# Staging the dot products of the gate-table loop on the Vector engine, with the handshakes around it

A Trainium2 kernel in raw Bass, reviewed for correctness before it was run.

## The reference

~~~python
import math, functools
import jax, jax.numpy as jnp
from jax import lax
import numpy as np
D_MODEL = 1024
BATCH = 1
SEQ = 1024
DEPTH = 1
N_META = 16
MIX_WIDTH = D_MODEL
MIX_A = MIX_WIDTH // 2
MIX_B = MIX_WIDTH - MIX_A
N_POOL_GROUPS = 4
POOL_GROUP_DIM = MIX_A // N_POOL_GROUPS
POOL_WINDOWS = (2, 4, 8, 16)
N_CONV_HEADS = 8
CONV_WIDTH = 3
MIX_IN = MIX_A + 3 * MIX_B
N_PEER_HEADS = 8
N_KEYS = 128
N_EXPERTS = N_KEYS * N_KEYS
D_QUERY = 256
D_QUERY_HALF = D_QUERY // 2
PEER_TOPK = 16
TOKEN_BLOCK = 128
EPS = 1e-6
kernel_name = "hymba_pool_shortconv_peer_layer"
def rmsnorm(x, g):
    xf = x.astype(jnp.float32)
    y = xf * lax.rsqrt(jnp.mean(xf * xf, axis=-1, keepdims=True) + EPS)
    return (y * g.astype(jnp.float32)).astype(x.dtype)
def causal_pool_minus_self(u, window):
    L = u.shape[1]
    uf = u.astype(jnp.float32)
    c = jnp.cumsum(uf, axis=1)
    c_shift = jnp.pad(c, ((0, 0), (window, 0), (0, 0)))[:, :L]
    count = jnp.minimum(jnp.arange(1, L + 1), window).astype(jnp.float32)
    mean = (c - c_shift) / count[None, :, None]
    return (mean - uf).astype(u.dtype)
def pool_mixer(a, pool_w, pool_scale):
    B, L, _ = a.shape
    groups = a.reshape(B, L, N_POOL_GROUPS, POOL_GROUP_DIM)
    pooled = jnp.stack([causal_pool_minus_self(groups[:, :, g], POOL_WINDOWS[g])
                        for g in range(N_POOL_GROUPS)], axis=2)
    y = jnp.einsum('blgc,gcd->blgd', pooled, pool_w)
    return y.reshape(B, L, MIX_A) * pool_scale
def short_conv_mixer(b_gate, c_gate, val, conv_w):
    u = c_gate * val
    L = u.shape[1]
    up = jnp.pad(u, ((0, 0), (CONV_WIDTH - 1, 0), (0, 0)))
    conv = up[:, 0:L] * conv_w[0]
    for k in range(1, CONV_WIDTH):
        conv = conv + up[:, k:k + L] * conv_w[k]
    return b_gate * conv
def peer_retrieve(xn, w_query, sub_keys):
    T = xn.shape[0]
    q = (xn @ w_query).reshape(T, N_PEER_HEADS, 2, D_QUERY_HALF)
    s = jnp.einsum('thpc,hpkc->thpk', q.astype(jnp.float32), sub_keys.astype(jnp.float32))
    s1, i1 = lax.top_k(s[:, :, 0], PEER_TOPK)
    s2, i2 = lax.top_k(s[:, :, 1], PEER_TOPK)
    cand_s = (s1[..., :, None] + s2[..., None, :]).reshape(T, N_PEER_HEADS, PEER_TOPK * PEER_TOPK)
    cand_i = (i1[..., :, None] * N_KEYS + i2[..., None, :]).reshape(T, N_PEER_HEADS, PEER_TOPK * PEER_TOPK)
    top_s, pos = lax.top_k(cand_s, PEER_TOPK)
    idx = jnp.take_along_axis(cand_i, pos, axis=-1)
    gates = jax.nn.softmax(top_s, axis=-1)
    return idx, gates
def peer_experts(xn, idx, gates, expert_u, expert_v):
    T, D = xn.shape
    HK = N_PEER_HEADS * PEER_TOPK
    pad = (-T) % TOKEN_BLOCK
    xb = jnp.pad(xn, ((0, pad), (0, 0))).reshape(-1, TOKEN_BLOCK, D)
    ib = jnp.pad(idx.reshape(T, HK), ((0, pad), (0, 0))).reshape(-1, TOKEN_BLOCK, HK)
    gb = jnp.pad(gates.reshape(T, HK), ((0, pad), (0, 0))).reshape(-1, TOKEN_BLOCK, HK)
    def block(args):
        xblk, iblk, gblk = args
        u = expert_u[iblk]
        v = expert_v[iblk]
        act = jax.nn.gelu(jnp.einsum('tkd,td->tk', u, xblk).astype(jnp.float32), approximate=False)
        return jnp.einsum('tk,tkd->td', (gblk * act).astype(v.dtype), v)
    out = lax.map(block, (xb, ib, gb))
    return out.reshape(-1, D)[:T].astype(xn.dtype)
def setup_inputs(seed: int = 0) -> dict:
    key = jax.random.key(seed)
    ks = jax.random.split(key, 16)
    f32 = jnp.float32
    nrm = lambda k, shape, scale: jax.random.normal(k, shape, f32) * scale
    gain = lambda k, shape: 1.0 + 0.02 * jax.random.normal(k, shape, f32)
    return {
        "x": jax.random.normal(ks[0], (BATCH, SEQ, D_MODEL), f32),
        "meta_tokens": nrm(ks[1], (N_META, D_MODEL), 1.0),
        "norm_mix_g": gain(ks[2], (DEPTH, D_MODEL)),
        "w_in": nrm(ks[3], (DEPTH, D_MODEL, MIX_IN), D_MODEL ** -0.5),
        "pool_w": nrm(ks[4], (DEPTH, N_POOL_GROUPS, POOL_GROUP_DIM, POOL_GROUP_DIM), POOL_GROUP_DIM ** -0.5),
        "pool_scale": 1.0 + 0.1 * jax.random.normal(ks[5], (DEPTH, MIX_A), f32),
        "conv_w": nrm(ks[6], (DEPTH, CONV_WIDTH, MIX_B), CONV_WIDTH ** -0.5),
        "norm_a_g": gain(ks[7], (DEPTH, MIX_A)),
        "norm_b_g": gain(ks[8], (DEPTH, MIX_B)),
        "w_out": nrm(ks[9], (DEPTH, MIX_WIDTH, D_MODEL), MIX_WIDTH ** -0.5),
        "norm_ffn_g": gain(ks[10], (DEPTH, D_MODEL)),
        "w_query": nrm(ks[11], (DEPTH, D_MODEL, N_PEER_HEADS * D_QUERY), D_MODEL ** -0.5),
        "sub_keys": nrm(ks[12], (DEPTH, N_PEER_HEADS, 2, N_KEYS, D_QUERY_HALF), D_QUERY_HALF ** -0.5),
        "expert_u": nrm(ks[13], (DEPTH, N_EXPERTS, D_MODEL), D_MODEL ** -0.5),
        "expert_v": nrm(ks[14], (DEPTH, N_EXPERTS, D_MODEL), 0.5),
        "norm_final_g": gain(ks[15], (D_MODEL,)),
    }
def reference(x, meta_tokens, norm_mix_g, w_in, pool_w, pool_scale, conv_w, norm_a_g, norm_b_g,
              w_out, norm_ffn_g, w_query, sub_keys, expert_u, expert_v, norm_final_g):
    B = x.shape[0]
    meta = jnp.broadcast_to(meta_tokens.astype(x.dtype)[None], (B, N_META, D_MODEL))
    h = jnp.concatenate([meta, x], axis=1)
    for layer in range(DEPTH):
        xn = rmsnorm(h, norm_mix_g[layer])
        proj = xn @ w_in[layer]
        a = proj[..., :MIX_A]
        b_gate = proj[..., MIX_A:MIX_A + MIX_B]
        c_gate = proj[..., MIX_A + MIX_B:MIX_A + 2 * MIX_B]
        val = proj[..., MIX_A + 2 * MIX_B:]
        ya = rmsnorm(pool_mixer(a, pool_w[layer], pool_scale[layer]), norm_a_g[layer])
        yb = rmsnorm(short_conv_mixer(b_gate, c_gate, val, conv_w[layer]), norm_b_g[layer])
        h = h + jnp.concatenate([ya, yb], axis=-1) @ w_out[layer]
        if layer == DEPTH - 1:
            h = h[:, N_META:]
        Bh, Lh, _ = h.shape
        xf = rmsnorm(h, norm_ffn_g[layer]).reshape(Bh * Lh, D_MODEL)
        idx, gates = peer_retrieve(xf, w_query[layer], sub_keys[layer])
        h = h + peer_experts(xf, idx, gates, expert_u[layer], expert_v[layer]).reshape(Bh, Lh, D_MODEL)
    return rmsnorm(h, norm_final_g)
_drawn_inputs = setup_inputs
def setup_inputs(seed=0):
    import zlib
    import numpy as np
    out = dict(_drawn_inputs(seed))
    spreads = {}
    factors = {'meta_tokens': 2.734,
     'norm_a_g': 30.076,
     'norm_b_g': 31.472,
     'norm_final_g': 23.553,
     'norm_ffn_g': 16.868}
    for name, (base, spread) in spreads.items():
        noise = np.random.default_rng([zlib.crc32(name.encode()), seed]).standard_normal(out[name].shape)
        drawn = base * np.exp(spread * noise) if base else spread * noise
        out[name] = __import__('jax').numpy.asarray(drawn.astype(out[name].dtype))
    for name, factor in factors.items():
        out[name] = (out[name] * factor).astype(out[name].dtype)
    return out
~~~

## The kernel before

This version passed the check below.

Parts that the change does not touch are left out, as marked.

~~~python
import concourse.bass as bass
from concourse import mybir
from concourse.alu_op_type import AluOpType as ALU
from contextlib import ExitStack
import numpy as np
FP32 = mybir.dt.float32
U32 = mybir.dt.uint32
BF16 = mybir.dt.bfloat16
ACT = mybir.ActivationFunctionType
AX = mybir.AxisListType
P = 128
D = 1024
KD = D // P
SEQ, META = 1024, 16
HALVES = 2
HT = SEQ // HALVES
TT = HT // P
TILES = SEQ // P
COLS = HT + META
HB = COLS // 2
CT = 16
NG = 4
HEADS, KEYS, TOPK = 8, 128, 16
HP = 2 * HEADS
HK = HEADS * TOPK
SLOTW = 512
EPS = 1e-6
LOWEST = -3.0e38
DENSE_TILES = TT
BLOCKS = TILES - DENSE_TILES
RING = 8
GJ = 8
GROUPS = KEYS // GJ
TURNS = BLOCKS - 1
PER_TURN = GROUPS // TURNS
ITEMS = 2 * GJ * PER_TURN
LAST_ITEMS = 2 * GJ * (GROUPS - TURNS * PER_TURN)
SUMS = 2 * DENSE_TILES
assert SUMS == GJ
USLOTS = 4
HOTS = 8
HOTBUFS = 4
HOT_ROWS = HK * HOTS // HT
assert HOT_ROWS * HOTBUFS == RING
CHUNK = 32
def program(nc, hT, x, w_in, w_out, w_query, sub_keys, pool_w, small, rows_g, expert_u, expert_v, uT, out):
    h2_d = nc.dram_tensor("h2_scratch", (TILES, P, D), FP32, kind="Internal").ap()
    xf_d = nc.dram_tensor("xf_scratch", (TILES, P, D), FP32, kind="Internal").ap()
    s_d = nc.dram_tensor("score_scratch", (TILES, P, HP * KEYS), FP32, kind="Internal").ap()
    xfT_d = nc.dram_tensor("xfT_scratch", (HALVES, P, KD, HT), FP32, kind="Internal").ap()
    g_d = nc.dram_tensor("gate_tables", (GROUPS, P, HT * GJ), FP32, kind="Internal").ap()
# ... lines 52 to 56 left out
    NSTEP = len(steps)
    PAIRS = 4
# ... lines 59 to 66 left out
    LOADS = 10
    ctx = ExitStack()
    with ctx:
        def sb(name, shape, dt=FP32):
            return ctx.enter_context(nc.sbuf_tensor(name, shape, dt))
        def sem(name):
            return ctx.enter_context(nc.semaphore(name))
        arena = sb("arena", [P, 43008])
        views = {}
        def place(names):
# ... lines 77 to 89 left out
        place([("uslot", (USLOTS, D)), ("vrows", (GJ, D)), ("gtab", (HT * GJ,)), ("gated", (GJ, HT)),
               ("sums", (DENSE_TILES, D)), ("xfT", (KD, HT)), ("acts", (2, HT)), ("ring", (RING, D)), ("xf", (D,)),
               ("h2", (D,)), ("acc", (2, D)), ("junk32", (D,))])
        place([("before", (USLOTS * D + GJ * D + HT * GJ,)), ("hots", (HOTBUFS * 2 * HOTS * KEYS,))])
# ... lines 94 to 98 left out
        junk = views["junk32"].bitcast(BF16).rearrange("p (r d) -> p r d", r=2)
        hots = views["hots"].rearrange("p (c s t j) -> p c s t j", c=HOTBUFS, s=2, j=KEYS)
        tables = vrows.rearrange("p a b -> p (a b)").rearrange("p (c g t j) -> p c g t j", c=2, g=GROUPS, t=CHUNK)
        ranking = sb("ranking", [P, HP * KEYS])
        work = sb("work", [P, 4 * KEYS])
        col = sb("col", [P, 16])
        smalls = sb("smalls", [P, 32])
        g_final = sb("g_final", [P, D])
        ident = sb("ident", [P, P])
        ones = sb("ones", [P, P])
        iota = sb("iota", [P, KEYS])
        tops = sb("tops", [P, HP, TOPK])
        topi = sb("topi", [P, HP, TOPK], U32)
        best = sb("best", [P, HEADS, TOPK])
        pos = sb("pos", [P, HEADS, TOPK], U32)
        digit = sb("digit", [P, 2, 2, TOPK], U32)
        half_i = sb("half_i", [P, 2, HK])
        route = sb("route", [P, 3, DENSE_TILES, HK])
        routeT = sb("routeT", [P, 3, DENSE_TILES, P])
        keysT = routeT[:].rearrange("p m t k -> p m (t k)")
        gexp = sb("gexp", [P, HEADS, TOPK])
        gsum = sb("gsum", [P, 2, DENSE_TILES * HEADS])
        idx_u = sb("idx_u", [P, HK], U32)
        idx_now = sb("idx_now", [P, RING], U32)
        idx_v = sb("idx_v", [P, HK], U32)
        gates = sb("gates", [P, HK])
        dots = sb("dots", [P, HK])
        gelu = sb("gelu", [P, HK])
        weight = sb("weight", [P, HK])
        psum = ctx.enter_context(nc.psum_tensor("pairs", [P, PAIRS, 2 * HT], FP32))
        bank = [psum[:, n // 2, (n % 2) * HT:(n % 2 + 1) * HT] for n in range(8)]
        s_bank, o_bank, g_bank = bank[0:2], bank[2:6], bank[0:4]
        g_mix, pscale = smalls[:, 0:8], smalls[:, 8:12]
        convw = smalls[:, 12:24].rearrange("p (w c) -> p w c", w=3)
        g_ab = smalls[:, 24:32]
        eps = col[:, 0:1]
        const_in = sem("const_in")
        const_dve = sem("const_dve")
        const_pool = sem("const_pool")
        w_loaded = [sem(f"w_loaded{i}") for i in range(2)]
        w_used = sem("w_used")
        xT_loaded = sem("xT_loaded")
        xt_loaded = [sem(f"xt_loaded{i}") for i in range(2)]
        squares = sem("squares")
        pe_step = sem("pe_step")
        act_emptied = sem("act_emptied")
        dve_emptied = sem("dve_emptied")
        emptied = {"act": act_emptied, "dve": dve_emptied}
        std_ready = sem("std_ready")
        xn_ready = sem("xn_ready")
        pooled = sem("pooled")
        conv_done = sem("conv_done")
        y_ready = sem("y_ready")
        xf_ready = sem("xf_ready")
        kept = [sem(f"kept{i}") for i in range(2)]
        xfT_kept = sem("xfT_kept")
        scores_kept = sem("scores_kept")
        s_loaded = sem("s_loaded")
        s_used = sem("s_used")
        xf_in = sem("xf_in")
        h2_in = sem("h2_in")
        routed_u = sem("routed_u")
        routed_v = sem("routed_v")
        shifted = sem("shifted")
        exped = sem("exped")
        row_in = [sem(f"row_in{i}") for i in range(RING)]
        rows_used = sem("rows_used")
        pool_go = sem("pool_go")
        sp_go = sem("sp_go")
        act_go = sem("act_go")
        pe_go = sem("pe_go")
        dve_go = sem("dve_go")
        gelu_done = sem("gelu_done")
        h3_ready = sem("h3_ready")
        root_done = sem("root_done")
        out_ready = sem("out_ready")
        out_kept = sem("out_kept")
        mixers_done = sem("mixers_done")
        d_shifted = sem("d_shifted")
        d_exped = sem("d_exped")
        d_gates = sem("d_gates")
        turned = sem("turned")
        turned_out = sem("turned_out")
        hot_ready = sem("hot_ready")
        hot_gated = sem("hot_gated")
        table_full = sem("table_full")
        table_out = sem("table_out")
        table_kept = [sem(f"table_kept{i}") for i in range(2)]
        xfT_in = sem("xfT_in")
        u_in = [sem(f"u_in{i}") for i in range(USLOTS)]
        v_in = [sem(f"v_in{i}") for i in range(2)]
        g_in = sem("g_in")
        s_full = sem("s_full")
        act_ready = sem("act_ready")
        w_ready = sem("w_ready")
        o_full = sem("o_full")
        o_added = sem("o_added")
        d_h2_in = sem("d_h2_in")
        block = ctx.enter_context(nc.Block())
        @block.sync
        def _(sp):
# ... lines 200 to 204 left out
            with sp.Fori(0, HALVES) as h:
                sp.wait_ge(pe_step, h * NSTEP + 1)
                sp.sem_inc(sp_go, 1)
                sp.dma_start(xnT, hT[:, :, bass.ds(h * HT, COLS)]).then_inc(xT_loaded, 16)
                for n in range(LOADS):
                    if n == 6:
                        for t in range(TT):
                            sp.wait_ge(xf_ready, h * TT + t + 1)
                            sp.sem_inc(sp_go, 1)
                            row = bass.ds(h * TT + t, 1)
                            sp.dma_start(h2_d[row, :, :].rearrange("o p n -> (o p) n"), h2b[:, t % 2, :]).then_inc(kept[t % 2], 16)
                            sp.dma_start(xf_d[row, :, :].rearrange("o p n -> (o p) n"), xfb[:, t % 2, :]).then_inc(kept[t % 2], 16)
                        _, until = emptied_until(position["turn", TT - 1])
                        sp.wait_ge(act_emptied, (h + 1) * per_half["act"] + until)
                        sp.sem_inc(sp_go, 1)
                        sp.dma_start(xfT_d[bass.ds(h, 1), :, :, :].rearrange("o p k t -> (o p) k t"), xnT[:, :, 0:HT]).then_inc(xfT_kept, 16)
                    sp.wait_ge(w_used, h * LOADS + n + 1)
                    sp.sem_inc(sp_go, 1)
# ... lines 223 to 225 left out
                for t in range(TT):
                    _, until = emptied_until(position["score", 2 * t + 1])
                    sp.wait_ge(act_emptied, (h + 1) * per_half["act"] + until)
                    sp.sem_inc(sp_go, 1)
                    sp.dma_start(s_d[bass.ds(h * TT + t, 1), :, :].rearrange("o p n -> (o p) n"), scores[:]).then_inc(scores_kept, 16)
                sp.wait_ge(scores_kept, h * (16 * TT) + 16 * TT)
                sp.wait_ge(kept[0], h * 64 + 64)
# ... lines 233 to 236 left out
            def load_u(g, j):
                sp.wait_ge(s_full, g * GJ + j + 1)
                sp.sem_inc(sp_go, 1)
                sp.dma_start(uslot[:, j % USLOTS, :], uT[bass.ds(g * GJ + j, 1), :, :].rearrange("o p n -> (o p) n")).then_inc(u_in[j % USLOTS], 16)
            def load_v(g, half):
                sp.wait_ge(o_full, g * SUMS + 1)
                sp.sem_inc(sp_go, 1)
                n = GJ // 2
                sp.dma_start(vrows[:, half * n:(half + 1) * n, :].rearrange("p j d -> p (j d)"),
                             v_rows[:, bass.ds(g * (GJ * D) + half * (n * D), n * D)]).then_inc(v_in[half], 16)
            sp.dma_start(xfT, xfT_d[0, :, :, :]).then_inc(xfT_in, 16)
            for j in range(USLOTS):
                load_u(0, j)
            with sp.Fori(0, HT // (2 * CHUNK)) as it:
                for c in range(2):
                    sp.wait_ge(table_out, it * (CHUNK // 2) + (c + 1) * (CHUNK // 4) + 4)
                    sp.sem_inc(sp_go, 1)
                    sp.dma_start(g_d[:, :, bass.ds((it * 2 + c) * (CHUNK * GJ), CHUNK * GJ)].rearrange("g p n -> p g n"),
                                 tables[:, c].rearrange("p g t j -> p g (t j)")).then_inc(table_kept[c], 16)
            sp.wait_ge(table_kept[0], 16 * HT // (2 * CHUNK))
            sp.wait_ge(table_kept[1], 16 * HT // (2 * CHUNK))
            def load_group(g, more):
                sp.wait_ge(w_ready, g * GJ + 2)
                sp.sem_inc(sp_go, 1)
                sp.dma_start(gtab, g_d[bass.ds(g, 1), :, :].rearrange("o p n -> (o p) n")).then_inc(g_in, 16)
                load_v(g, 0)
                load_u(g, 4)
# ... lines 264 to 272 left out
            load_group(GROUPS - 1, False)
            sp.wait_ge(rows_used, BLOCKS * 2 * HK + RING)
            sp.dma_start(ring[:, 0:DENSE_TILES, :], h2_d[0:DENSE_TILES, :, :].rearrange("t p d -> p t d")).then_inc(d_h2_in, 16)
        @block.gpsimd
        def _(pool):
# ... lines 278 to 282 left out
            with pool.Fori(0, DENSE_TILES + 1) as t:
                pool.wait_ge(s_used, t + 1)
                pool.wait_ge(scores_kept, t * 16 + 16)
                pool.sem_inc(pool_go, 1)
                pool.dma_start(ranking[:], s_d[bass.ds(t, 1), :, :].rearrange("o p n -> (o p) n")).then_inc(s_loaded, 16)
            tile = lambda d, n: d[bass.ds(n + DENSE_TILES, 1), :, :].rearrange("o p n -> (o p) n")
            def gather(table, idx, r, k, slot):
                pool.wait_ge(rows_used, r + 1)
                pool.sem_inc(pool_go, 1)
                nc.gpsimd.indirect_dma_start(out=ring[:, slot, :], out_offset=None, in_=table,
                                             in_offset=bass.IndirectOffsetOnAxis(ap=idx[:, k:k + 1], axis=0)).then_inc(row_in[slot], 16)
            pool.wait_ge(routed_u, 1)
            pool.dma_start(xf, tile(xf_d, 0)).then_inc(xf_in, 16)
# ... lines 296 to 298 left out
            pool.dma_start(ranking[:], tile(s_d, 1)).then_inc(s_loaded, 16)
            def hots_times_gates(it, rows):
                for c in range(HOTBUFS):
                    pool.wait_ge(hot_ready, it * HOTBUFS + c + 1)
                    pool.sem_inc(pool_go, 1)
                    nc.gpsimd.tensor_tensor(hots[:, c, 1], hots[:, c, 1],
                                            keysT[:, 2, bass.ds((it * HOTBUFS + c) * HOTS, HOTS)].unsqueeze(2).to_broadcast([P, HOTS, KEYS]),
                                            ALU.mult).then_inc(hot_gated, 1)
                    if rows:
                        slot = c * HOT_ROWS
                        r = it * RING + RING + slot
                        pool.wait_ge(rows_used, r + HOT_ROWS)
                        pool.sem_inc(pool_go, 1)
                        nc.gpsimd.tensor_copy(idx_now[:, slot:slot + HOT_ROWS], idx_u[:, bass.ds(r, HOT_ROWS)])
# ... lines 313 to 319 left out
            def gather_out(b, xf_next):
                pool.wait_ge(routed_v, b + 1)
                pool.sem_inc(pool_go, 1)
                for n in range(HK):
                    if n == RING and xf_next:
                        pool.wait_ge(rows_used, b * (2 * HK) + HK + RING)
                        pool.sem_inc(pool_go, 1)
                        pool.dma_start(xf, tile(xf_d, b + 1)).then_inc(xf_in, 16)
# ... lines 328 to 332 left out
            with pool.Fori(0, TURNS) as b:
# ... lines 334 to 336 left out
                for n in range(HK):
                    if n == RING:
                        pool.wait_ge(s_used, b + DENSE_TILES + 3)
                        pool.sem_inc(pool_go, 1)
                        pool.dma_start(ranking[:], s_d[bass.ds((b + 2) % BLOCKS + DENSE_TILES, 1), :, :].rearrange("o p n -> (o p) n")).then_inc(s_loaded, 16)
                    gather(expert_u, idx_u, b * (2 * HK) + 2 * HK + n, n, n % RING)
            gather_out(BLOCKS - 1, False)
        @block.tensor
        def _(pe):
# ... lines 346 to 440 left out
            with pe.Fori(0, HT // (HOTBUFS * HOTS)) as it:
                for c in range(HOTBUFS):
                    pe.wait_ge(hot_gated, it * HOTBUFS + c + 1)
                    for m in range(2):
                        pe.wait_ge(table_out, it * (2 * HOTBUFS) + 2 * c + m + 1)
                        pe.sem_inc(pe_go, 1)
                        for q in range(4):
# ... lines 448 to 476 left out
        def _(act):
# ... lines 478 to 480 left out
            with act.Fori(0, HALVES) as h:
# ... lines 482 to 485 left out
                for t in range(2):
                    act.dma_start(xt[:, t, :], x[bass.ds(h * TT + t, 1), :, :].rearrange("o p n -> (o p) n")).then_inc(xt_loaded[t], 16)
                act.wait_ge(xT_loaded, h * 16 + 16)
                act.wait_ge(pe_step, h * NSTEP + 1)
# ... lines 490 to 515 left out
                for t in range(TT):
                    act.wait_ge(dve_emptied, (h + 1) * TT + t + 1)
                    nc.scalar.activation(squared, h2b[:, t % 2, :], ACT.Square, accum_out=col[:, 1 + t:2 + t])
                    act.drain()
                    nc.scalar.activation(col[:, 5 + t:6 + t], col[:, 1 + t:2 + t], ACT.Sqrt, bias=eps, scale=1.0 / D).then_inc(std_ready, 1)
                    if t < 2:
                        act.dma_start(xt[:, t, :], x[bass.ds(h * TT + t + 2, 1), :, :].rearrange("o p n -> (o p) n")).then_inc(xt_loaded[t], 16)
                for t in range(TT):
                    pair = full("turn", t)
# ... lines 525 to 543 left out
            nc.scalar.activation(gexp[:].rearrange("p h k -> p (h k)"), weight[:], ACT.Exp).then_inc(exped, 1)
            def tables_out(it, first):
                for n in range(CHUNK // 2):
                    c, m = n // (CHUNK // 4), n % (CHUNK // 4)
                    if m == 0 and not first:
                        act.wait_ge(table_kept[c], it * 16)
                        act.sem_inc(act_go, 1)
                    act.wait_ge(table_full, it * (CHUNK // 2) + n + 2 * HOTBUFS + 1)
                    nc.scalar.activation(tables[:, c, :, 4 * m:4 * m + 4, :].rearrange("p g t j -> p t g j"),
                                         g_bank[n % 4].rearrange("p (t g j) -> p t g j", t=4, g=GROUPS), ACT.Copy).then_inc(table_out, 1)
            tables_out(0, True)
            with act.Fori(1, HT // (2 * CHUNK)) as it:
                tables_out(it, False)
            def gelu_tiles(b, first, count):
                for n in range(first, first + count):
                    act.wait_ge(s_full, b * (GJ * PER_TURN) + n + USLOTS + 1)
                    act.wait_ge(w_ready, b * (GJ * PER_TURN) + n + 1)
                    act.sem_inc(act_go, 1)
                    nc.scalar.activation(acts[:, n % 2, :], s_bank[n % 2], ACT.Gelu).then_inc(act_ready, 1)
            def gelu_dots(b):
                act.wait_ge(rows_used, b * (2 * HK) + RING + HK)
                nc.scalar.activation(gelu[:], dots[:], ACT.Gelu).then_inc(gelu_done, 1)
            def last_norm(b):
                act.wait_ge(h3_ready, b + 2)
                nc.scalar.activation(acc[:, 1, :], acc[:, 0, :], ACT.Square, accum_out=col[:, 9:10])
                act.drain()
                nc.scalar.activation(col[:, 10:11], col[:, 9:10], ACT.Sqrt, bias=eps, scale=1.0 / D).then_inc(root_done, 1)
            def store(b):
                act.wait_ge(out_ready, b + 1)
                act.sem_inc(act_go, 1)
                act.dma_start(out[bass.ds(b + DENSE_TILES, 1), :, :].rearrange("o p n -> (o p) n"), acc[:, 1, :]).then_inc(out_kept, 16)
            n_out = gated_before(ITEMS // 2)
            gelu_dots(0)
            with act.Fori(0, TURNS) as b:
                gelu_tiles(b, 0, n_out)
                last_norm(b)
                act.wait_ge(shifted, b + 2)
                nc.scalar.activation(gexp[:].rearrange("p h k -> p (h k)"), weight[:], ACT.Exp).then_inc(exped, 1)
                store(b)
                gelu_tiles(b, n_out, GJ * PER_TURN - n_out)
                gelu_dots(b + 1)
            gelu_tiles(TURNS, 0, LAST_ITEMS // 2)
            last_norm(BLOCKS - 1)
            store(BLOCKS - 1)
            for t in range(DENSE_TILES):
                act.wait_ge(h3_ready, BLOCKS + t + 2)
                nc.scalar.activation(ring[:, DENSE_TILES, :], sums[:, t, :], ACT.Square, accum_out=col[:, 9:10])
                act.drain()
                nc.scalar.activation(col[:, 10:11], col[:, 9:10], ACT.Sqrt, bias=eps, scale=1.0 / D).then_inc(root_done, 1)
                act.wait_ge(out_ready, BLOCKS + t + 1)
                act.dma_start(out[t, :, :], ring[:, t, :]).then_inc(out_kept, 16)
            act.wait_ge(out_kept, 16 * TILES)
        @block.vector
        def _(dve):
            nc.vector.memset(ident[:], 1.0).then_inc(const_dve, 1)
            nc.vector.memset(ones[:], 1.0).then_inc(const_dve, 1)
            nc.vector.memset(eps, EPS).then_inc(const_dve, 1)
            dve.sem_inc(dve_emptied, per_half["dve"])
            dve.sem_inc(rows_used, RING)
            dve.sem_inc(s_used, 1)
            dve.sem_inc(h3_ready, 1)
# ... lines 605 to 623 left out
            def rank_pairs(q):
# ... lines 625 to 627 left out
                for hd, c, _ in two:
                    nc.vector.tensor_tensor(c.rearrange("p (a b) -> p a b", a=TOPK),
                                            tops[:, 2 * hd, :].unsqueeze(2).to_broadcast([P, TOPK, TOPK]),
                                            tops[:, 2 * hd + 1, :].unsqueeze(1).to_broadcast([P, TOPK, TOPK]), ALU.add)
                dve.drain()
                for hd, c, _ in two:
# ... lines 634 to 652 left out
                dve.drain()
                nc.vector.tensor_tensor(hot, hot, topi[:, 4 * q:4 * q + 4, :].unsqueeze(2).to_broadcast([P, 4, TOPK, TOPK]), ALU.mult)
                dve.drain()
                nc.vector.tensor_reduce(half_i[:, :, 2 * q * TOPK:(2 * q + 2) * TOPK].rearrange("p s (h k) -> p h s k", h=2),
                                        hot.rearrange("p (h s) k a -> p h s k a", s=2), AX.X, ALU.add)
                dve.drain()
            def keep_dense(t):
# ... lines 660 to 673 left out
            def mixers(h):
# ... lines 675 to 680 left out
                for k in range(KD):
                    nc.vector.scalar_tensor_tensor(out=xnT[:, k, :], in0=xnT[:, k, :], scalar=g_mix[:, k:k + 1],
                                                   in1=rstd[:, 0:COLS], op0=ALU.mult, op1=ALU.mult).then_inc(xn_ready, 1)
                if h == 1:
                    rank_dense(0)
                for g in range(NG):
# ... lines 687 to 695 left out
                    nc.vector.scalar_tensor_tensor(out=yT[:, g, :], in0=src[:, META:COLS], scalar=1.0 / width,
                                                   in1=a[:, META:COLS], op0=ALU.mult, op1=ALU.subtract).then_inc(pooled, 1)
                    dve.drain()
                if h == 1:
# ... lines 700 to 702 left out
                for g in range(NG):
                    act_has("proj", 12 + g)
                    b_gate, c_gate, val = (proj[:, 4 * q + g, :] for q in (1, 2, 3))
                    nc.vector.tensor_tensor(c_gate, c_gate, val, ALU.mult)
                    dve.drain()
                    nc.vector.tensor_scalar(tA[:, META:COLS], c_gate[:, META - 2:COLS - 2], convw[:, 0, g:g + 1], None, ALU.mult)
                    dve.drain()
                    nc.vector.scalar_tensor_tensor(out=tB[:, META:COLS], in0=c_gate[:, META - 1:COLS - 1], scalar=convw[:, 1, g:g + 1],
                                                   in1=tA[:, META:COLS], op0=ALU.mult, op1=ALU.add)
                    dve.drain()
                    nc.vector.scalar_tensor_tensor(out=tA[:, META:COLS], in0=c_gate[:, META:COLS], scalar=convw[:, 2, g:g + 1],
                                                   in1=tB[:, META:COLS], op0=ALU.mult, op1=ALU.add)
                    dve.drain()
                    nc.vector.tensor_tensor(val[:, 0:HT], b_gate[:, META:COLS], tA[:, META:COLS], ALU.mult).then_inc(conv_done, 1)
                act_has("ynorm", 0)
                nc.vector.reciprocal(rstd, std)
                dve.drain()
                for k in range(KD):
                    src = proj[:, k if k < NG else 8 + k, 0:HT]
                    r = rstd[:, 0:HT] if k < NG else rstd[:, HT:2 * HT]
                    nc.vector.scalar_tensor_tensor(out=yT[:, k, :], in0=src, scalar=g_ab[:, k:k + 1], in1=r,
                                                   op0=ALU.mult, op1=ALU.mult).then_inc(y_ready, 1)
                for t in range(TT):
                    n = position["outp", t]
                    dve.wait_ge(pe_step, h * NSTEP + n + 2)
                    dve.wait_ge(xt_loaded[t % 2], h * 32 + 16 * (t // 2) + 16)
                    if t >= 2:
                        dve.wait_ge(kept[t % 2], h * 64 + 32 * (t // 2))
                    nc.vector.tensor_tensor(h2b[:, t % 2, :], psum[:, n % PAIRS, :], xt[:, t % 2, :], ALU.add).then_inc(dve_emptied, 1)
                    dve.wait_ge(std_ready, h * TT + t + 1)
                    nc.vector.reciprocal(col[:, 11 + t % 2:12 + t % 2], col[:, 5 + t:6 + t])
# ... lines 734 to 736 left out
                    nc.vector.scalar_tensor_tensor(out=xfb[:, t % 2, :], in0=h2b[:, t % 2, :], scalar=col[:, 11 + t % 2:12 + t % 2],
                                                   in1=g_ffn, op0=ALU.mult, op1=ALU.mult).then_inc(xf_ready, 1)
                    if h == 1:
                        rank_pairs(t)
# ... lines 741 to 746 left out
            dve.wait_ge(d_exped, 1)
            nc.vector.tensor_reduce(gsum[:, 0, :], scores_d, AX.X, ALU.add)
            dve.drain()
            nc.vector.reciprocal(gsum[:, 1, :], gsum[:, 0, :])
            dve.drain()
            nc.vector.tensor_tensor(scores_d, scores_d, gsum[:, 1, :].unsqueeze(2).to_broadcast([P, DENSE_TILES * HEADS, TOPK]),
                                    ALU.mult).then_inc(d_gates, 1)
            def experts_of(idx):
                return nc.vector.scalar_tensor_tensor(out=idx[:], in0=half_i[:, 0, :], scalar=float(KEYS), in1=half_i[:, 1, :],
                                                      op0=ALU.mult, op1=ALU.add)
            def hand_over():
                nc.vector.tensor_tensor(weight[:].rearrange("p (h k) -> p h k", h=HEADS), best[:],
                                        best[:, :, 0:1].to_broadcast([P, HEADS, TOPK]), ALU.subtract).then_inc(shifted, 1)
                experts_of(idx_v).then_inc(routed_v, 1)
                dve.drain()
                dve.sem_inc(s_used, 1)
            def normalise(b):
                dve.wait_ge(exped, b + 1)
                nc.vector.tensor_reduce(gsum[:, 0, 0:HEADS], gexp[:], AX.X, ALU.add)
                dve.drain()
                nc.vector.reciprocal(gsum[:, 1, 0:HEADS], gsum[:, 0, 0:HEADS])
                dve.drain()
                nc.vector.tensor_tensor(gates[:].rearrange("p (h k) -> p h k", h=HEADS), gexp[:],
                                        gsum[:, 1, 0:HEADS].unsqueeze(2).to_broadcast([P, HEADS, TOPK]), ALU.mult)
                dve.drain()
            def dense_item(b, item):
                g, m = item // (2 * GJ), item % (2 * GJ)
                if m < GJ:
                    if m == 0:
                        dve.wait_ge(g_in, b * (16 * PER_TURN) + 16 * g + 16)
                    dve.wait_ge(act_ready, b * (GJ * PER_TURN) + g * GJ + m + 3)
                    nc.vector.tensor_tensor(gated[:, m, :], acts[:, m % 2, :],
                                            gtab.rearrange("p (t j) -> p t j", j=GJ)[:, :, m], ALU.mult).then_inc(w_ready, 1)
                else:
                    n = m - GJ
                    dve.wait_ge(o_full, b * (SUMS * PER_TURN) + g * SUMS + n + 2)
                    piece = sums[:, n // 2, (n % 2) * HT:(n % 2 + 1) * HT]
                    nc.vector.tensor_tensor(piece, piece, o_bank[n % 4], ALU.add).then_inc(o_added, 1)
            def row_ready(r, cycle, slot):
                dve.wait_ge(row_in[slot], cycle * 16 + 16)
                dve.wait_ge(rows_used, r + RING - 1)
            def dot(k, slot):
                nc.vector.tensor_tensor_reduce(out=junk[:, slot % 2, :], in0=ring[:, slot, :], in1=xf, scale=1.0, scalar=0.0,
                                               op0=ALU.mult, op1=ALU.add, accum_out=dots[:, bass.ds(k, 1)]).then_inc(rows_used, 1)
            def weigh(k):
                row = ring[:, k % RING, :]
                if k < 2:
                    nc.vector.tensor_scalar(acc[:, k, :], row, weight[:, k:k + 1], None, ALU.mult).then_inc(rows_used, 1)
                else:
                    nc.vector.scalar_tensor_tensor(out=acc[:, k % 2, :], in0=row, scalar=weight[:, k:k + 1], in1=acc[:, k % 2, :],
                                                   op0=ALU.mult, op1=ALU.add).then_inc(rows_used, 1)
            def output_rows(b, items, rank_next):
                dve.wait_ge(gelu_done, b + 1)
                nc.vector.tensor_tensor(weight[:], gelu[:], gates[:], ALU.mult)
                dve.drain()
                done = 0
                for n in range(HK):
                    row_ready(b * (2 * HK) + HK + n, b * (2 * HK // RING) + (HK + n) // RING, n % RING)
                    weigh(n)
                    while done < items(n + 1):
                        dense_item(b, done)
                        done += 1
                    if rank_next and n % 14 == 13 and n < 112:
                        piece = n // 14
                        if piece == 0:
                            dve.wait_ge(s_loaded, b * 16 + 16 * (DENSE_TILES + 2))
                        rank_keys(piece) if piece < 4 else rank_pairs(piece - 4)
                        if piece == 7:
                            experts_of(idx_u).then_inc(routed_u, 1)
                dve.drain()
                nc.vector.tensor_tensor(acc[:, 0, :], acc[:, 0, :], acc[:, 1, :], ALU.add)
                dve.drain()
                dve.wait_ge(h2_in, b * 16 + 16)
                nc.vector.tensor_tensor(acc[:, 0, :], acc[:, 0, :], h2, ALU.add).then_inc(h3_ready, 1)
                if rank_next:
                    hand_over()
            def finish(b):
                dve.wait_ge(root_done, b + 1)
                nc.vector.reciprocal(col[:, 13:14], col[:, 10:11])
                dve.drain()
                nc.vector.scalar_tensor_tensor(out=acc[:, 1, :], in0=acc[:, 0, :], scalar=col[:, 13:14], in1=g_final[:],
                                               op0=ALU.mult, op1=ALU.mult).then_inc(out_ready, 1)
            def turn(b):
                share = lambda n: n * ITEMS // (2 * HK)
                output_rows(b, share, True)
                done = share(HK)
                dve.wait_ge(xf_in, b * 16 + 32)
                for n in range(HK):
                    row_ready(b * (2 * HK) + 2 * HK + n, b * (2 * HK // RING) + (2 * HK + n) // RING, n % RING)
                    dot(n, n % RING)
                    if n == RING // 2:
                        finish(b)
                    while done < share(HK + n + 1):
                        dense_item(b, done)
                        done += 1
                normalise(b + 1)
                dve.wait_ge(out_kept, b * 16 + 16)
            dve.wait_ge(s_loaded, 16 * (DENSE_TILES + 1))
            for q in range(4):
                rank_keys(q)
            for q in range(4):
                rank_pairs(q)
            dve.wait_ge(mixers_done, 1)
            experts_of(idx_u).then_inc(routed_u, 1)
            hand_over()
            dve.wait_ge(turned_out, DENSE_TILES)
            dve.wait_ge(xf_in, 16)
            with dve.Fori(0, HT // (HOTBUFS * HOTS)) as it:
                for c in range(HOTBUFS):
                    dve.wait_ge(table_full, it * (2 * HOTBUFS) + 2 * c + 2)
                    dve.sem_inc(dve_go, 1)
                    for side in range(2):
                        last = nc.vector.tensor_tensor(hots[:, c, side], iota[:].unsqueeze(1).to_broadcast([P, HOTS, KEYS]),
                                                       keysT[:, side, bass.ds((it * HOTBUFS + c) * HOTS, HOTS)].unsqueeze(2).to_broadcast([P, HOTS, KEYS]),
                                                       ALU.is_equal)
                    last.then_inc(hot_ready, 1)
                    for i in range(HOT_ROWS):
                        slot = c * HOT_ROWS + i
                        row_ready(it * RING + slot, it, slot)
                        dot(it * RING + slot, slot)
            normalise(0)
            dve.wait_ge(table_full, HT // 4 + 2 * HOTBUFS)
            nc.vector.memset(sums.rearrange("p t d -> p (t d)"), 0.0)
            dve.drain()
            with dve.Fori(0, TURNS) as b:
                turn(b)
            output_rows(BLOCKS - 1, lambda n: min(n // 5, LAST_ITEMS), False)
            finish(BLOCKS - 1)
            dve.wait_ge(d_h2_in, 16)
            for t in range(DENSE_TILES):
                nc.vector.tensor_tensor(sums[:, t, :], sums[:, t, :], ring[:, t, :], ALU.add).then_inc(h3_ready, 1)
                dve.wait_ge(root_done, BLOCKS + t + 1)
                nc.vector.reciprocal(col[:, 13:14], col[:, 10:11])
                dve.drain()
                nc.vector.scalar_tensor_tensor(out=ring[:, t, :], in0=sums[:, t, :], scalar=col[:, 13:14], in1=g_final[:],
                                               op0=ALU.mult, op1=ALU.mult).then_inc(out_ready, 1)
def kernel(x, meta_tokens, norm_mix_g, w_in, pool_w, pool_scale, conv_w, norm_a_g, norm_b_g, w_out, norm_ffn_g,
           w_query, sub_keys, expert_u, expert_v, norm_final_g):
    import concourse.bacc as bacc
    from concourse.bass_utils import run_bass_kernel_spmd
    a = lambda v: np.asarray(v)
    tiles_first = lambda w: np.ascontiguousarray(w.reshape(KD, P, -1).transpose(1, 0, 2))
    per_partition = lambda v: v.reshape(-1, P).T
    x2 = a(x)[0]
    h = np.concatenate([a(meta_tokens), x2], axis=0)
    small = np.concatenate([per_partition(a(norm_mix_g)[0]), per_partition(a(pool_scale)[0]),
                            per_partition(a(conv_w)[0].reshape(-1)), per_partition(a(norm_a_g)[0]),
# ... lines 894 to 911 left out
    args = [nc.dram_tensor(n, v.shape, mybir.dt.from_np(v.dtype), kind="ExternalInput").ap() for n, v in arrays.items()]
    result = nc.dram_tensor("out", (TILES, P, D), FP32, kind="ExternalOutput").ap()
# ... lines 914 to 917 left out
~~~

## The change

While the dense gate tables are built, the Vector engine also computes the first sparse tile's 128 expert dot products, eight per loop trip. The change gives each reduction a fixed accumulator column in a small `dots_now` buffer and copies the eight results into `dots` once per trip, so only the copy has a register-held address. ScalarE waits on a new semaphore, `dots_kept`, before the first GELU over `dots`. A `dve_go` increment is also added after the wait for the next tile's scores, giving that wait its own carrier as elsewhere in the kernel.

~~~diff
--- before.py
+++ after.py
@@ -122,8 +122,9 @@
         idx_now = sb("idx_now", [P, RING], U32)
         idx_v = sb("idx_v", [P, HK], U32)
         gates = sb("gates", [P, HK])
         dots = sb("dots", [P, HK])
+        dots_now = sb("dots_now", [P, RING])
         gelu = sb("gelu", [P, HK])
         weight = sb("weight", [P, HK])
         psum = ctx.enter_context(nc.psum_tensor("pairs", [P, PAIRS, 2 * HT], FP32))
         bank = [psum[:, n // 2, (n % 2) * HT:(n % 2 + 1) * HT] for n in range(8)]
@@ -167,8 +168,9 @@
         sp_go = sem("sp_go")
         act_go = sem("act_go")
         pe_go = sem("pe_go")
         dve_go = sem("dve_go")
+        dots_kept = sem("dots_kept")
         gelu_done = sem("gelu_done")
         h3_ready = sem("h3_ready")
         root_done = sem("root_done")
         out_ready = sem("out_ready")
@@ -572,8 +574,9 @@
                 act.wait_ge(out_ready, b + 1)
                 act.sem_inc(act_go, 1)
                 act.dma_start(out[bass.ds(b + DENSE_TILES, 1), :, :].rearrange("o p n -> (o p) n"), acc[:, 1, :]).then_inc(out_kept, 16)
             n_out = gated_before(ITEMS // 2)
+            act.wait_ge(dots_kept, HK // RING)
             gelu_dots(0)
             with act.Fori(0, TURNS) as b:
                 gelu_tiles(b, 0, n_out)
                 last_norm(b)
@@ -784,11 +787,11 @@
                     nc.vector.tensor_tensor(piece, piece, o_bank[n % 4], ALU.add).then_inc(o_added, 1)
             def row_ready(r, cycle, slot):
                 dve.wait_ge(row_in[slot], cycle * 16 + 16)
                 dve.wait_ge(rows_used, r + RING - 1)
-            def dot(k, slot):
+            def dot(to, slot):
                 nc.vector.tensor_tensor_reduce(out=junk[:, slot % 2, :], in0=ring[:, slot, :], in1=xf, scale=1.0, scalar=0.0,
-                                               op0=ALU.mult, op1=ALU.add, accum_out=dots[:, bass.ds(k, 1)]).then_inc(rows_used, 1)
+                                               op0=ALU.mult, op1=ALU.add, accum_out=to).then_inc(rows_used, 1)
             def weigh(k):
                 row = ring[:, k % RING, :]
                 if k < 2:
                     nc.vector.tensor_scalar(acc[:, k, :], row, weight[:, k:k + 1], None, ALU.mult).then_inc(rows_used, 1)
@@ -809,8 +812,9 @@
                     if rank_next and n % 14 == 13 and n < 112:
                         piece = n // 14
                         if piece == 0:
                             dve.wait_ge(s_loaded, b * 16 + 16 * (DENSE_TILES + 2))
+                            dve.sem_inc(dve_go, 1)
                         rank_keys(piece) if piece < 4 else rank_pairs(piece - 4)
                         if piece == 7:
                             experts_of(idx_u).then_inc(routed_u, 1)
                 dve.drain()
@@ -832,9 +836,9 @@
                 done = share(HK)
                 dve.wait_ge(xf_in, b * 16 + 32)
                 for n in range(HK):
                     row_ready(b * (2 * HK) + 2 * HK + n, b * (2 * HK // RING) + (2 * HK + n) // RING, n % RING)
-                    dot(n, n % RING)
+                    dot(dots[:, n:n + 1], n % RING)
                     if n == RING // 2:
                         finish(b)
                     while done < share(HK + n + 1):
                         dense_item(b, done)
@@ -862,9 +866,11 @@
                     last.then_inc(hot_ready, 1)
                     for i in range(HOT_ROWS):
                         slot = c * HOT_ROWS + i
                         row_ready(it * RING + slot, it, slot)
-                        dot(it * RING + slot, slot)
+                        dot(dots_now[:, slot:slot + 1], slot)
+                dve.drain()
+                nc.vector.tensor_copy(dots[:, bass.ds(it * RING, RING)], dots_now[:]).then_inc(dots_kept, 1)
             normalise(0)
             dve.wait_ge(table_full, HT // 4 + 2 * HOTBUFS)
             nc.vector.memset(sums.rearrange("p t d -> p (t d)"), 0.0)
             dve.drain()
~~~

## The check

The check is the build for the chip, then a run in the instruction-level simulator with its race detector on. The run must end, and the outputs must be finite and agree with the reference within bounds. The ways it can end:

A. it passes
B. a data race: two accesses to the same memory (SBUF, PSUM or DRAM) that nothing orders, a PSUM bank conflict among them
C. a semaphore race: a wait that different increments can meet, or an increment or clear that is not ordered with a wait and can change what the wait sees
D. deadlock or hang: instructions wait on each other for ever, whether the build finds the cycle, the simulator stops, or the run times out
E. NaN or inf turns up in an output or on the way
F. wrong values: finite, but they differ from the reference by more than the check allows
G. a read of memory that was never written or still holds another tile's data, or an access out of bounds
H. the build refuses the kernel: no space, an operand or instruction that the hardware rules do not allow, or a check of the builder such as low-precision accumulation
I. the chip stops the program with an error

## The review, before the run

**`dots_now` reused across trips (least trusted).** Eight dots write columns 0 to 7. `dve.drain()` then orders them before `tensor_copy(dots[:, bass.ds(it * RING, RING)], dots_now[:])`, so read-after-write inside a trip is closed. Write-after-write between trips is closed by the same drain.

The remaining pair is the copy of trip `it`, which reads all eight columns, against the dots of trip `it+1`, which write them.

- The copy increments only `dots_kept`, and DVE never waits on it. No drain follows the copy.
- The next trip waits on `table_full`, which PE raises after using earlier hot buffers. That says nothing about the copy.
- `row_ready` waits for `rows_used >= r + RING - 1`. With the initial 8, this means that dot r-2 is complete.
- For slot 0 of trip 1, r = 8 and the wait is 15, so seven dots (0 to 6) are done. For slot 1 the wait is 16, so dots 0 to 7 are done. All of these precede the copy.
- From slot 2 on, a dot issued after the copy has completed, which helps only if in-order completion counts.

So the writes of `dots_now[:, 0:1]` and `dots_now[:, 1:2]` follow the copy's read by queue order alone. Two `is_equal` operations of 1024 elements stand between them, so values should not be damaged in practice. The question is whether the race detector accepts same-engine write-after-read without a semaphore or drain.

The surrounding code suggests caution:

- `junk` has two slots, with the explicit `rows_used` wait between writers.
- The reciprocal column alternates as `11 + t % 2`.
- The pool loop drains after its last read of `src`, before the next group. Part of that loop is not shown, so its exact hazard is an inference.

No visible unchanged place relies on bare queue order for such a pair. The Trainium skill's VectorE page says that the per-operation flush does not make a same-engine read-after-write safe. It does not settle write-after-read.

**`dots`.** The 16 copies write disjoint groups of eight columns, 16 × 8 = 128 = HK. ACT waits `dots_kept >= HK // RING` = 16, then `rows_used >= 136`, before `gelu_dots(0)`. Later dots write `dots[:, n:n + 1]` only after `output_rows` waits for `gelu_done`, so that reuse is ordered. In the turns the dots still write `dots` directly, so `rows_used` remains the right signal there.

**Semaphores.** `dots_kept` has one kind of increment, from one engine, and its single wait needs all 16. `dve_go` gains three increments, one per turn, and no wait on it is visible. `rows_used` counts are unchanged.

**Deadlock.** ACT reaches the new wait after its table loop. The DVE loop needs nothing that ACT does after it, so no cycle appears.

**Space.** The declared SBUF buffers sum to about 208,608 bytes per partition, and the new buffer adds 32. The Trainium skill's SBUF page gives about 208 KiB usable (212,992 bytes), so it fits.

**Operands.** The copy is fp32 SBUF to SBUF, [128, 8] on both sides, and the offset is a whole number of elements. The kernel already had a register-held DVE output in the old `accum_out`, so the build should accept it.

**Uninitialised reads and numerics.** All eight columns are written before each copy. Row `it * RING + slot` lands in the same column of `dots` as before. The arithmetic is identical, and the fp32 copy adds no rounding.

**PSUM.** The change touches no bank.

The forecast rests on the missing drain or wait after the copy. A detector that exempts same-engine write-after-read would let this version pass.

Chances: A 0.38, B 0.53, C 0.01, D 0.01, E 0.01, F 0.02, G 0.01, H 0.02, I 0.01.

Forecast: B.

## The result

The version failed with a data race.

~~~text
RaceCondition: Single-core race (core 0)
WRITE(dots_now) without proper synchronization with prior op READ(dots_now) which is DVE instruction #910, but this WRITE is only synchronized with DVE instructions through #909.
Prior Instruction I-6468 : DVE TensorCopy out=[dt.float32@dots_set:R[DVE_tmp_6471][[128, 128], [1, 8]]] in=[dt.float32@dots_now_set:[[8, 128], [1, 8]]]  update:S[dots_kept]++1
Current Instruction I-6373 : DVE TENSOR_TENSOR_REDUCE wait:S[rows_used]>=R[DVE_tmp_6370] out=[dt.bfloat16@arena_set+83968:[[86016, 128], [1, 1024]], dt.float32@dots_now_set:[[8, 128], [1, 1]]] in=[dt.float32@arena_set+29696:[[43008, 128], [1, 1024]], dt.float32@arena_set+37888:[[43008, 128], [1, 1024]], 0, 1] isa_opcode=174 verify=True op_name=TENSOR_TENSOR_REDUCE rd1_en=True subdim=0 shape=CustomDveShape.TTSS imm2=0.0 row=1 perf_max=0 stateful=False 
~~~

## The repair

A later version passed the same check. Against the failing version:

~~~diff
--- before.py
+++ after.py
@@ -864,18 +864,19 @@
                                                        keysT[:, side, bass.ds((it * HOTBUFS + c) * HOTS, HOTS)].unsqueeze(2).to_broadcast([P, HOTS, KEYS]),
                                                        ALU.is_equal)
                     last.then_inc(hot_ready, 1)
                     for i in range(HOT_ROWS):
                         slot = c * HOT_ROWS + i
                         row_ready(it * RING + slot, it, slot)
                         dot(dots_now[:, slot:slot + 1], slot)
                 dve.drain()
                 nc.vector.tensor_copy(dots[:, bass.ds(it * RING, RING)], dots_now[:]).then_inc(dots_kept, 1)
+                dve.drain()
             normalise(0)
             dve.wait_ge(table_full, HT // 4 + 2 * HOTBUFS)
             nc.vector.memset(sums.rearrange("p t d -> p (t d)"), 0.0)
             dve.drain()
             with dve.Fori(0, TURNS) as b:
                 turn(b)
             output_rows(BLOCKS - 1, lambda n: min(n // 5, LAST_ITEMS), False)
             finish(BLOCKS - 1)
             dve.wait_ge(d_h2_in, 16)
~~~

## Why

The fault lies in these lines of the gate-table loop:

`dot(dots_now[:, slot:slot + 1], slot)`

`dve.drain()`

`nc.vector.tensor_copy(dots[:, bass.ds(it * RING, RING)], dots_now[:]).then_inc(dots_kept, 1)`

Each of the 16 trips writes the same eight columns of `dots_now` and then reads all of them in the copy. The drain stands before the copy, so it orders the dots of a trip before the copy. No drain and no DVE wait on `dots_kept` stands after the copy, so nothing orders its read before the first of the next trip's writes.

The earliest such pair is the copy of trip 0 and the slot 0 dot of trip 1. Each wait on the Vector engine between them can be counted:

- The `table_full` wait for `c` = 0 of trip 1 is 10. It concerns PE's work on a hot buffer that DVE filled early in trip 0, before the copy.
- The `row_in` wait for slot 0 follows a gather that the Pool engine releases on `rows_used`. For that row the Pool wait is 8 + 2 = 10, which two dots satisfy.
- The `rows_used` wait is r + RING - 1 = 8 + 7 = 15. The counter starts at 8, so it covers dots 0 to 6.
- `dots_kept`, the only semaphore the copy raises, is waited on by ScalarE alone, after its table loop.

The second of the two `is_equal` operations between the pair raises `hot_ready`, which DVE does not wait on. DVE is therefore ordered only up to the drain. This fits the message: the copy is instruction #910, and the write is synchronised "only" through #909, the instruction directly before it. The write is `dt.float32@dots_now_set:[[8, 128], [1, 1]]`. It shows no offset, which is column 0, and it carries a `rows_used` wait.

Slot 1 of trip 1 is exposed in the same way: its wait is 16, which means dots 0 to 7. Slot 2 waits for 17, which includes a dot issued after the copy. The printed run reports only one pair, so it does not show how the checker treats the later slots.

The old code had no such pair, because `accum_out=dots[:, bass.ds(k, 1)]` gave every dot of the loop its own column.

The repair adds one line, `dve.drain()` after the copy and inside the loop. The copy must then be finished before the next trip's dots begin, for every column and every trip. This is a real order between the read and the writes, and it cures the fault rather than hiding it. The version with it passed the same check. The repair changes nothing else. The ScalarE wait on `dots_kept` and the added `dve_go` increment stayed as they were, so neither had a part in the failure.

A DVE wait on `dots_kept` before the trip's first dot, or two alternating `dots_now` buffers with a matching wait, might also serve; not run. The message does not state the loop trip, and it does not say whether #909 is the drain or the last dot.

## On a chip

Nothing shown settles harm on a chip: the copy reads only eight elements per partition, and two 1024-element operations stand in the same queue before the first overwrite, so damage looks unlikely. The Trainium skill's page "VectorE: DVE Perf Modes" reports stale data for a same-engine read after a write with no semaphore, but gives no measurement for a write after a read.

## The review in hindsight

The review was right, and it named the exact pair. The deciding step was to look past the drain before the copy and ask what orders the copy of one trip against the dots of the next. It found that "The copy increments only `dots_kept`, and DVE never waits on it. No drain follows the copy."

It then did the arithmetic for `rows_used`, 15 for slot 0 and 16 for slot 1, and showed that both waits can be met before the copy. The reported write is to column 0, one of the two columns it singled out.

Its open question was whether the race detector exempts a same-engine write after a read. The run answers that it does not. The review had supporting evidence in the code, such as the alternating column `11 + t % 2`, and still left 0.38 on a pass.

## What to carry to other kernels

When results that had their own addresses are moved into a small fixed buffer that every loop trip uses again, check two orders: writes before the copy out, and the copy out before the next trip's writes. A drain before the copy gives only the first. Count each semaphore wait between the copy and the next write, and see whether at least one of them cannot be met until the copy has finished. In this run the race detector did not take queue order on the Vector engine as enough for a write after a read.
